# A change to a kernel

A Trainium2 kernel in raw Bass for eight cores. Each change is traced through the code before it is run; then its result is given, and at the end why.

## The inputs

From the reference program:

~~~python
D_MODEL = 1024
BATCH = 8
SEQ = 2048
DEPTH = 2
N_A_LAYERS = DEPTH // 2
N_B_LAYERS = DEPTH - N_A_LAYERS
D_FF = 2816
LRU_WIDTH = D_MODEL
LRU_BLOCKS = 4
LRU_BLOCK_WIDTH = LRU_WIDTH // LRU_BLOCKS
CONV_WIDTH = 4
RG_C = 8.0
N_HEADS = 8
QK_DIM = 64
V_DIM = 2 * QK_DIM
KV_WIDTH = N_HEADS * (2 * QK_DIM + V_DIM)
ROPE_THETA = 10000.0
Q_BLOCK = 128
EPS = 1e-6
kernel_name = "yoco_hawk_diffattn_macaron"
def setup_inputs(seed: int = 0) -> dict:
    key = jax.random.key(seed)
    ks = jax.random.split(key, 32)
    f32 = jnp.float32
    nrm = lambda k, shape, fan_in: jax.random.normal(k, shape, f32) * (fan_in ** -0.5)
    gain = lambda k, shape: 1.0 + 0.02 * jax.random.normal(k, shape, f32)
    small = lambda k, shape: 0.01 * jax.random.normal(k, shape, f32)
    R = LRU_WIDTH
    u = jax.random.uniform(ks[14], (N_A_LAYERS, R), f32, 0.9, 0.999)
    a0 = u ** (1.0 / RG_C)
    rg_lambda = jnp.log(a0) - jnp.log1p(-a0)
    return {
        "x": jax.random.normal(ks[0], (BATCH, SEQ, D_MODEL), f32),
        "ffn1_norm": gain(ks[1], (DEPTH, D_MODEL)),
        "ffn1_w_in": nrm(ks[2], (DEPTH, D_MODEL, 2 * D_FF), D_MODEL),
        "ffn1_w_out": nrm(ks[3], (DEPTH, D_FF, D_MODEL), D_FF),
        "mix_norm": gain(ks[4], (DEPTH, D_MODEL)),
        "ffn2_norm": gain(ks[5], (DEPTH, D_MODEL)),
        "ffn2_w_in": nrm(ks[6], (DEPTH, D_MODEL, 2 * D_FF), D_MODEL),
        "ffn2_w_out": nrm(ks[7], (DEPTH, D_FF, D_MODEL), D_FF),
        "rg_w_in": nrm(ks[8], (N_A_LAYERS, D_MODEL, 2 * R), D_MODEL),
        "rg_b_in": small(ks[9], (N_A_LAYERS, 2 * R)),
        "rg_conv_w": nrm(ks[10], (N_A_LAYERS, CONV_WIDTH, R), CONV_WIDTH),
        "rg_conv_b": small(ks[11], (N_A_LAYERS, R)),
        "rg_gate_w": nrm(ks[12], (N_A_LAYERS, LRU_BLOCKS, LRU_BLOCK_WIDTH, 2 * LRU_BLOCK_WIDTH), LRU_BLOCK_WIDTH),
        "rg_gate_b": small(ks[13], (N_A_LAYERS, LRU_BLOCKS, 2 * LRU_BLOCK_WIDTH)),
        "rg_lambda": rg_lambda,
        "rg_w_out": nrm(ks[15], (N_A_LAYERS, R, D_MODEL), R),
        "rg_b_out": small(ks[16], (N_A_LAYERS, D_MODEL)),
        "kv_norm": gain(ks[17], (D_MODEL,)),
        "w_kv": nrm(ks[18], (D_MODEL, KV_WIDTH), D_MODEL),
        "diff_w_q": nrm(ks[19], (N_B_LAYERS, D_MODEL, N_HEADS * 2 * QK_DIM), D_MODEL),
        "diff_lambda": 0.1 * jax.random.normal(ks[20], (N_B_LAYERS, 4, QK_DIM), f32),
        "diff_subln": gain(ks[21], (N_B_LAYERS, V_DIM)),
        "diff_w_o": nrm(ks[22], (N_B_LAYERS, N_HEADS * V_DIM, D_MODEL), N_HEADS * V_DIM),
        "final_norm": gain(ks[23], (D_MODEL,)),
    }
~~~

## The kernel

This version passes the check below. Parts that the changes do not touch are left out, as marked.

~~~python
import math
from contextlib import ExitStack
import numpy as np
import ml_dtypes
import concourse.bass as bass
import concourse.mybir as mybir
from concourse.bass_utils import run_bass_kernel_spmd
F32 = mybir.dt.float32
BF16 = mybir.dt.bfloat16
AF = mybir.ActivationFunctionType
ALU = mybir.AluOpType
AX = mybir.AxisListType
T = 2048
D = 1024
KD = 8
FF = 2816
NFF = 22
NB = 512
NTB = 4
EPS = 1e-6
# ... lines 21 to 38 left out
FGROUPS = [[0, 1, 2, 3], [4, 5, 6, 7, 8], [9, 10, 11, 12, 13], [14, 15, 16, 17], [18, 19, 20, 21]]
# ... lines 40 to 42 left out
GAINS = [("ffn1_norm0",), ("mix_norm0",), ("ffn2_norm0",), ("ffn1_norm1",), ("mix_norm1",),
         ("ffn2_norm1",), ("final_norm",)]
class Count:
    def __init__(self, sem, step=1):
        self.sem = sem
        self.step = step
        self.n = 0
        self.at = {}
    def up(self, name):
        self.n += self.step
        self.at[name] = self.n
        return self.sem, self.step
# ... lines 55 to 57 left out
class Queue:
    def __init__(self, eng, counting):
        self.eng = eng
        self.counting = counting
        self.seen = {}
        self.held = None
    def wait_ge(self, count, name):
        if self.counting:
            return
        v = count.at[name]
        if self.seen.get(count, 0) >= v:
            return
        self.seen[count] = v
        if self.held is not None:
            self.eng.wait_ge(*self.held)
        self.held = (count.sem, v)
    def go(self, ins):
        if self.held is not None:
            ins._wait_ge(*self.held)
            self.held = None
        return ins
    def end(self):
        if self.held is not None:
            self.eng.wait_ge(*self.held)
# ... lines 82 to 160 stand in the diff
                yield "ca", 0, 0
# ... lines 162 to 176 stand in the diff
    yield "xe", 0, 3, 6
    yield "ca", 0, 2
    yield "cv", 0, 3
# ... lines 180 to 185 left out
    for i in range(NHALF):
        j = i + 1
        more = j < NHALF
        tb = i // 2 - 1
# ... lines 190 to 218 left out
        yield "gb", i, 3, last
        yield "ge", i, 3, last
# ... lines 221 to 232 stand in the diff
        yield "ex", i, 0
        if more:
# ... lines 235 to 265 left out
        if out:
            yield "oe", tb, 6, 7
            yield "oe", tb, 7, 6
# ... lines 269 to 278 stand in the diff
            yield "xm", j + 1, 0, 0
            yield "xm", j + 1, 1, 1
# ... lines 281 to 286 left out
            if i % 2:
                yield "gb", j, 1, 7
# ... lines 289 to 296 stand in the diff
    out = []
    for kind, which in kinds:
# ... lines 299 to 305 left out
class Filler:
    def __init__(self, units, banks):
        self.units = list(units)
        self.banks = banks
        self.now = None
        self.n = 0
        self.credit = 0.0
        self.between = []
# ... lines 314 to 345 left out
    def flush(self):
        for st in self.emit(1e9):
            yield st
        self.credit = 0.0
def kv_order():
    yield ("rope",)
# ... lines 352 to 366 stand in the diff
    for st in f.flush():
        yield st
    yield ("ones1",)
    todo = []
# ... lines 371 to 375 left out
    for i in range(n):
# ... lines 377 to 383 left out
        if i + 1 < n:
            if ASTEPS[i + 1][0] != p:
                for st in f.flush():
                    yield st
            yield "s", i + 1
# ... lines 389 to 396 stand in the diff
        if p == 3 and (hd, qb, kt) == (0, 2, 0):
            for m in FGROUPS[0]:
# ... lines 399 to 402 left out
        for due, st in [t for t in todo if t[0] <= i]:
# ... lines 404 to 407 left out
        todo = [t for t in todo if t[0] > i]
# ... lines 409 to 413 left out
    for due, st in todo:
# ... lines 415 to 417 left out
            yield st
    held, f.between = f.between, []
# ... lines 420 to 427 stand in the diff
    for st in late:
        yield st
    for st in f.flush():
        yield st
BLOCKS = []
# ... lines 433 to 440 left out
def build_program():
    nc = bass.Bass("TRN2", target_bir_lowering=False)
    def dram_in(name, shape, dt=F32):
        return nc.dram_tensor(name, list(shape), dt, kind="ExternalInput").ap()
    xT = dram_in("xT", [D, T])
    cvec_d = dram_in("cvec", [128, NCV])
# ... lines 447 to 453 stand in the diff
    rg_w_out = dram_in("rg_w_out", [1, D, D])
    w_pair = {k: dram_in(n, [4, 128, KD, 256]) for k, n in (("Q", "wq_pairs"), ("K", "wk_pairs"), ("V", "wv_pairs"))}
# ... lines 456 to 458 left out
    with ExitStack() as es:
        es.enter_context(nc.allow_low_precision("bf16 matmul operands, fp32 accumulation"))
        def region(name, nbytes):
            return es.enter_context(nc.sbuf_tensor(name, [128, nbytes // 4], F32))[:]
# ... lines 463 to 480 left out
        def PS(i, a=0, b=NB):
            return PSUM[:, i * NB + a:i * NB + b]
        def cv(name, c=0, n=1):
            return CVB[:, CV[name] + c:CV[name] + c + n]
# ... lines 485 to 490 stand in the diff
        HT2 = view(R1, 0, F32, (KD, T))
        XN0 = view(R1, 0, BF16, (KD, T))
        XN2 = view(R0, 0, BF16, (KD, T))
        XC = view(R1, 32768, BF16, (KD, T))
# ... lines 495 to 500 left out
        def root(k, tb):
            return ROOT3[tb] if k == 3 else ROOT5[tb % 2] if k == 5 else RSTD[tb % 2]
        G = view(R2, 0, BF16, (5, T))
        WIN_A = [view(R2, 20480 + i * 4096, BF16, (2, KD, 128)) for i in range(4)]
        WIN_B = [view(R1, 32768 + i * 4096, BF16, (2, KD, 128)) for i in range(4)]
        WIN_OF = [WIN_A, WIN_B, WIN_A, WIN_A]
        WOUT = [view(R2, 36864 + i * 2048, BF16, (D,)) for i in range(10)]
        OUTS = [view(R0, 32768 + i * 16384, F32, (KD, NB)) for i in range(2)]
# ... lines 509 to 518 left out
        HG = [view(R2, o, BF16, (NB,)) for o in (1024, 2048, 3072, 5120, 6144, 7168, 14336, 15360)]
        ROPE = view(R2, 0, F32, (2, T))
        XST = [view(R2, 16384 + i * 1024, BF16, (NB,)) for i in range(4)]
        WP = {"Q": view(R2, 20480, BF16, (KD, 256)), "K": view(R2, 24576, BF16, (KD, 256)),
              "V": view(R2, 28672, BF16, (KD, 256))}
        VVB = [view(R2, 32768, BF16, (16, 2, 130)), view(R0, 32768, BF16, (16, 2, 130))]
        KTB = [view(R2, 41088, BF16, (2, T)), view(R0, 41088, BF16, (2, T))]
        QTB = [view(R2, 49280, BF16, (2, T)), view(R0, 49280, BF16, (2, T))]
        PT = [view(R2, 57472 + i * 2048, BF16, (2, NB)) for i in range(3)]
        TT4 = [view(R2, 63616 + i * 2048, F32, (NB,)) for i in range(5)]
        DLAM = view(R2, 71808, F32, (256,))
        OP = view(R2, 73856, F32, (4, 128))
        SQF = view(R0, 57472, F32, (4, 128))
        OSB = view(R0, 59520, F32, (8, 129))
        ONB = [view(R0, 63680, BF16, (4, 128)), view(R2, 75904, BF16, (4, 128))]
        OT = view(R0, 0, BF16, (8, T))
        WO = view(R2, 0, BF16, (KD, D))
        WOF = [view(R2, 20480 + i * 4096, F32, (D,)) for i in range(2)]
# ... lines 537 to 543 stand in the diff
        wri_v = rg_w_in[0].rearrange("(kc p) n -> p kc n", p=128)
        counters = []
        def counter(name, step=1):
            counters.append(Count(es.enter_context(nc.semaphore(name)), step))
            return counters[-1]
        cvec_in, c16_in, rope_in, dlam_in = (counter(n, 16) for n in ("cvec_in", "c16_in", "rope_in", "dlam_in"))
        x_in = [counter("x_in%d" % i, 16) for i in range(NTB + 1)]
        win_in = [counter("win_in%d" % i, 16) for i in range(4)]
# ... lines 552 to 559 left out
        stored = [counter("stored%d" % i, 16) for i in range(2)]
        squared, summed, logged, rooted, normed = (counter(n) for n in ("squared", "summed", "logged", "rooted", "normed"))
        up, gated, mixed, down, added = (counter(n) for n in ("up", "gated", "mixed", "down", "added"))
        setup = counter("setup")
# ... lines 564 to 571 left out
        proj_ps, v_sb, turned, rot = (counter(n) for n in ("proj_ps", "v_sb", "turned", "rot"))
# ... lines 573 to 575 left out
        def walk():
            for name in STAGES:
# ... lines 578 to 584 left out
                    for st in rg_order():
                        yield st
# ... lines 587 to 609 stand in the diff
                return q.go(e.matmul(out, lhsT, rhs, start=first, stop=final, skip_group_check=shared))
            def fill(bank, count, name):
                if emptied[bank]:
                    q.wait_ge(*emptied[bank])
                emptied[bank] = (count, name)
# ... lines 615 to 627 stand in the diff
                    WIN = WIN_OF[s]
                    XN = XN2 if s == 3 else XN0
# ... lines 630 to 659 stand in the diff
                    _, i, c, bank = st
                    ch = 4 * (i % 2) + c
                    q.wait_ge(wri_in[1], 0)
                    fill(bank, gelued, (i, c))
                    for kc in range(KD):
                        ins = matmul(PS(bank), WRB[:, kc, ch * 128:(ch + 1) * 128], XN0[:, kc, ts(i // 2)], kc == 0, kc == KD - 1)
                    ins.then_inc(*gate_ps.up((i, c)))
                elif what == "gt":
# ... lines 668 to 671 left out
                    for half in range(2):
                        bank = 2 + 2 * jj + half
                        fill(bank, acts if half else opened, ("r", i, c) if half else (i, c))
                        for kk in range(2):
                            lo = half * 256 + jj * 128
                            ins = matmul(PS(bank), WRG[:, n, kk, lo:lo + 128], XCB[kk], kk == 0, kk == 1)
# ... lines 678 to 726 left out
                elif what == "pv":
# ... lines 728 to 741 left out
                    for t, mp in order:
# ... lines 743 to 749 left out
                        ins = matmul(PS(bank, (a % 3) * 129, (a % 3) * 129 + 129), PT[i % 3][:, mp, t * 128:(t + 1) * 128],
                                     VVB[p % 2][:, kt, hd, 0:129], opens, kt == 4 * qb + t, True)
                    ins.then_inc(*pv_ps.up(i))
                elif what == "turn":
# ... lines 754 to 756 left out
                    for t in range(4):
                        ins = q.go(e.transpose(PTR[bank][:, t, :], ONB[BLOCKS.index(b) % 2][:, t, :], IDENT))
                    ins.then_inc(*tr_ps.up(b))
            q.end()
        def scalar(e, counting):
            q = Queue(e, counting)
            pair = 0
            def act(out, in_, func, bias=0.0, scale=1.0):
# ... lines 765 to 806 stand in the diff
                    _, s, m, tb = st
                    q.wait_ge(up, (s, m, tb))
                    if s == 1 and m < 2 and tb == 0:
                        q.wait_ge(scanned, (NHALF - 2, 1 + m))
                    act(SG[pair], PS(2 * pair), AF.Silu).then_inc(*gated.up((s, m, tb)))
# ... lines 812 to 906 left out
        def vector(e, counting):
# ... lines 908 to 911 left out
            held = {}
# ... lines 913 to 917 left out
            def stt(out, in0, s, in1, op0, op1):
                return q.go(e.scalar_tensor_tensor(out, in0, s, in1, op0, op1))
            def tensor_tensor(out, in0, in1, op):
                return q.go(e.tensor_tensor(out, in0, in1, op))
            q.wait_ge(cvec_in, 0)
# ... lines 923 to 929 stand in the diff
                        q.wait_ge(up, ({1: 0, 3: 1, 4: 2}[k], NFF - 1, tb))
                    elif k == 2:
                        q.wait_ge(gate_ps, (2 * tb + 1, 3))
                    elif k == 5:
                        q.wait_ge(proj_ps, ("O", tb, KD - 1))
                    elif k == 6:
                        if tb == 0:
                            q.wait_ge(pv_ps, len(ASTEPS) - 1)
# ... lines 938 to 952 stand in the diff
                    j = FGROUPS[gi].index(m)
                    q.wait_ge(gated, (s, m, tb))
                    if gi:
                        q.wait_ge(down, (s, gi - 1, KD - 1, tb))
                        if s == 2 and gi == 1:
                            q.wait_ge(normed, (3, 3, "kv_norm", KD - 1))
                    elif s == 1:
                        if tb == 0:
                            if m < 2:
# ... lines 962 to 985 stand in the diff
                    tensor_scalar(dv("hgb", 0, 16), cv("rg_gate_b", 0, 16), 0.5, None, ALU.mult)
                    q.go(e.memset(dv("hist", 0, 24), 0.0))
                    q.go(e.memset(dv("hst", 0, 8), 0.0)).then_inc(*setup.up(0))
# ... lines 989 to 1020 left out
                elif what == "oe":
                    _, tb, mo, bank = st
                    q.wait_ge(down, ("r", tb, mo))
                    stt(HT0[:, mo, ts(tb)], PS(bank), cv("rg_b_out", mo), HT0[:, mo, ts(tb)], ALU.add, ALU.add).then_inc(*added.up(("r", tb, mo)))
                elif what == "rope":
                    q.wait_ge(down, final_down(2, NTB - 1))
                    q.go(e.memset(VVB[0][:, :, :, 128:129], 1.0)).then_inc(*ones_set.up(0))
                elif what == "ones1":
                    for tb in range(NTB):
                        q.wait_ge(spilled[tb], 0)
                    q.go(e.memset(VVB[1][:, :, :, 128:129], 1.0)).then_inc(*ones_set.up(1))
                elif what == "lambda":
# ... lines 1033 to 1038 stand in the diff
                    q.wait_ge(lam, "products")
                    for i in range(2):
                        ins = q.go(e.tensor_reduce(dv("lam_s", i), lp[:, 64 * i:64 * i + 64], AX.X, ALU.add))
                    ins.then_inc(*lam.up("sums"))
# ... lines 1043 to 1047 left out
                elif what == "done":
                    _, unit, bank = st
                    if unit[0] == "O":
                        _, tb, mo = unit
# ... lines 1052 to 1054 left out
                    elif unit[0] != "V":
# ... lines 1056 to 1060 left out
                        q.wait_ge(proj_ps, unit)
                        if held.get("rot"):
                            q.wait_ge(rot, held["rot"])
# ... lines 1064 to 1070 stand in the diff
                            tensor_tensor(tc, PS(bank), sinr, ALU.mult).then_inc(*turned.up(unit))
                            held["half"] = (ta, tc)
                        else:
                            tensor_tensor(ta, PS(bank), sinr, ALU.mult)
                            tensor_tensor(tc, PS(bank), cosr, ALU.mult).then_inc(*turned.up(unit))
# ... lines 1076 to 1116 left out
                    tensor_tensor(SQF, OP, OP, ALU.mult).then_inc(*epi.up(("sq", b)))
# ... lines 1118 to 1135 left out
        def gpsimd(e, counting):
            q = Queue(e, counting)
            for st in walk():
                what = st[0]
                if what == "win":
# ... lines 1141 to 1143 left out
                    else:
                        if s == 1:
                            q.wait_ge(x_ps, (NHALF - 1, 3))
                        elif s == 3:
                            q.wait_ge(wo_sb, 7)
# ... lines 1149 to 1155 stand in the diff
                        q.wait_ge(down, (s, GROUP_OF[m - 10], KD - 1, NTB - 1))
                    elif s == 1 and m == 0:
                        q.wait_ge(down, ("r", NTB - 1, KD - 1))
                    elif s == 2 and m == 0:
                        q.wait_ge(down, final_down(1, NTB - 1))
# ... lines 1161 to 1209 left out
                elif what == "s":
# ... lines 1211 to 1213 left out
                    if j >= 0:
                        for mp in range(2):
                            c0 = 128 * j
                            q.wait_ge(probs, (i, mp))
                            q.go(e.tensor_tensor(PT[i % 3][:, mp, c0:c0 + 128], PT[i % 3][:, mp, c0:c0 + 128], TRI, ALU.mult)).then_inc(*masked.up((i, mp)))
            q.end()
        def sync(e, counting):
            q = Queue(e, counting)
            xx = 0
            q.go(e.dma_start(out=CVB, in_=cvec_d)).then_inc(*cvec_in.up(0))
            q.go(e.dma_start(out=C16, in_=c16_d.rearrange("p (a b) -> p a b", a=3))).then_inc(*c16_in.up(0))
# ... lines 1225 to 1242 stand in the diff
                    q.go(e.dma_start(out=ROPE, in_=rope_d.rearrange("p (a t) -> p a t", a=2))).then_inc(*rope_in.up(0))
                elif what == "done" and st[1][0] in "KQ" and st[1][3] == 1:
# ... lines 1245 to 1247 left out
                    dst = (KTB if kind == "K" else QTB)[p % 2]
# ... lines 1249 to 1254 left out
                    for hf in range(2):
                        for hm in range(4):
                            q0 = (hm % 2) * 64 + hf * 32
                            ins = q.go(e.dma_start(out=dst[q0:q0 + 32, hm // 2, ts(tb)], in_=XST[2 * x + hf][hm * 32:hm * 32 + 32, :]))
                            ins.then_inc(*rot_in[x].up((kind, p, tb)))
                            rot_in[x].at[(kind, p)] = rot_in[x].n
                elif what == "reload":
# ... lines 1262 to 1265 left out
                    q.wait_ge(proj_ps, ("K", 3, NTB - 1, 1))
                    q.go(e.dma_start(out=HT2[:, :, ts(tb)], in_=hs_d[tb])).then_inc(*reloaded[tb].up(0))
                elif what == "wo":
                    hh = st[1]
                    if hh >= 2:
                        q.wait_ge(wo_sb, hh - 2)
# ... lines 1272 to 1279 stand in the diff
        for c in counters:
            c.n = 0
# ... lines 1282 to 1298 left out
def _host_consts():
# ... lines 1300 to 1308 left out
    kk = np.arange(128)[:, None]
    qq = np.arange(128)[None, :]
    c16[:, 2, :] = (qq >= kk).astype(np.float32)
    return rope, c16.reshape(128, 384).astype(ml_dtypes.bfloat16)
# ... lines 1313 to 1318 stand in the diff
        vec = np.asarray(vec, dtype=np.float32).reshape(-1)
        n = vec.shape[0] // 128
# ... lines 1321 to 1334 left out
def run(inputs, cores=8, trace=False):
# ... lines 1336 to 1341 left out
    w_kv = np.asarray(inputs["w_kv"], dtype=np.float32).reshape(D, 8, 256)
    wv = np.ascontiguousarray(w_kv[:, :, 128:256]).reshape(KD, 128, 4, 256)
# ... lines 1344 to 1352 stand in the diff
        "rg_w_out": np.ascontiguousarray(inputs["rg_w_out"], dtype=np.float32),
        "wq_pairs": _pair_cols(inputs["diff_w_q"][0]),
# ... lines 1355 to 1370 left out
~~~

## The check

Each version is built for the chip and then run in the instruction-level simulator with its race detector on. The run must end, and the outputs must be finite and agree with the reference within bounds. A version can fail by a data race, a semaphore race, a deadlock, NaN or inf, wrong values, a read of memory that it has not written, or a refusal by the build. The simulator fills memory that was never written with NaN and refuses most reads of bytes that still belong to an earlier tile.

## Change 1, to the kernel above

~~~diff
--- before.py
+++ after.py
@@ -82,79 +82,157 @@
             self.held = None
 IN_NORM = {0: 0, 1: 2, 2: 3, 3: 5}
 OUT_NORM = {0: 1, 1: 3, 2: 4, 3: 6}
+LAST = len(FGROUPS) - 1
+HALVES = (4, 5)
+def width(tb):
+    return NB if tb < NTB else NB // 2
+def n2(k, tb, lo=0, hi=KD):
+    return [("n2", k, tb, c) for c in range(lo, hi)]
+def norm1(k, tb, bank=7):
+    for c in range(KD):
+        yield "sq", k, tb, c
+    for c in range(KD):
+        yield "nm", k, tb, c, bank
+    yield "rt", k, tb, bank
+def late_norm(k, tb, bank=7):
+    return n2(k, tb - 1, 4, 6) + [("nm", k, tb, c, bank) for c in range(5, KD)] + [("rt", k, tb, bank)] + n2(k, tb - 1, 6, 8)
+def laid(steps, side, kinds, each):
+    side = list(side)
+    for st in steps:
+        yield st
+        if st[0] in kinds:
+            for _ in range(each):
+                if side:
+                    yield side.pop(0)
+    for st in side:
+        yield st
+class Banks:
+    def __init__(self, banks):
+        self.banks = banks
+        self.n = 0
+    def next(self):
+        self.n += 1
+        return self.banks[self.n % len(self.banks)]
+def ffn_head(s):
+    k = IN_NORM[s]
+    first = FGROUPS[0]
+    if s == 0:
+        for st in norm1(0, 0):
+            yield st
+        for st in n2(0, 0):
+            yield st
+        for tb in range(1, NTB):
+            early = tb > 1
+            yield "up", 0, first[0], tb - 1
+            if not early:
+                yield "up", 0, first[1], 0
+            for c in range(4):
+                yield "sq", 0, tb, c
+            yield "up", 0, first[1 if early else 2], tb - 1
+            for c in range(4):
+                yield "nm", 0, tb, c, 7
+                yield "sq", 0, tb, c + 4
+            for c in range(4, KD):
+                yield "nm", 0, tb, c, 7
+            yield "rt", 0, tb, 7
+            if early:
+                yield "up", 0, first[2], tb - 1
+            for st in n2(0, tb):
+                yield st
+            yield "up", 0, first[3], tb - 1
+        for m in first:
+            yield "up", 0, m, NTB - 1
+        return
+    units = [("up", s, m, tb) for tb in range(NTB) for m in first if tb or s not in (1, 2) or m >= 3 - s]
+    if s == 1:
+        side = [("nm", 2, 3, c, 7) for c in range(5, KD)] + [("rt", 2, 3, 7)] + n2(2, 2) + n2(2, 3)
+    elif s == 2:
+        side = late_norm(3, 3) + n2(3, 3) + [("kv", tb, c) for tb in range(NTB) for c in range(KD)]
+    else:
+        side = n2(5, 2) + [("sq", 5, 3, c) for c in range(4)]
+        for c in range(4):
+            side += [("nm", 5, 3, c, 7), ("sq", 5, 3, c + 4)]
+        side += [("nm", 5, 3, c, 7) for c in range(4, KD)] + [("rt", 5, 3, 7)] + n2(5, 3)
+    for st in laid(units, side, ("up",), 3 if s < 3 else 5):
+        yield st
 def ffn_order(s):
-    k = IN_NORM[s]
     if s < 3:
-        for m in FGROUPS[0] if s != 1 else ():
+        for m in FGROUPS[0] if s == 0 else ():
             yield "win", s, m
         for m in FGROUPS[0]:
             yield "wout", s, m
-    if s == 0:
-        for st in norm1(0, 0):
-            yield st
-        yield "n2", 0, 0
-        for st in norm1(0, 1):
-            yield st
-    for tb in range(NTB):
-        for m in FGROUPS[0]:
-            if (s, tb) != (1, 0) or m >= 2:
-                yield "up", s, m, tb
-        if s == 0:
-            if tb < 3:
-                yield "n2", 0, tb + 1
-            if tb < 2:
-                for st in norm1(0, tb + 2):
-                    yield st
-        elif tb == 0:
-            yield "n2", k, 2
-            for st in norm1(k, 3):
-                yield st
-        elif tb == 1:
-            yield "n2", k, 3
-        if s == 2 and tb:
-            for t in ((), (0,), (1, 2), (3,))[tb]:
-                yield "kv", t
+    for st in ffn_head(s):
+        yield st
+    banks = Banks([4, 5, 6])
     for m in (4, 5, 6):
         yield "win", s, m
-    for gi, grp in enumerate(FGROUPS):
-        final = gi == len(FGROUPS) - 1
+    for gi, grp in enumerate(FGROUPS[:LAST]):
         for m in grp if gi else ():
             if m + 3 < NFF:
                 yield "win", s, m + 3
-            for tb in range(NTB) if not final else ():
+            for tb in range(NTB):
                 yield "up", s, m, tb
-        if not final:
-            for m in FGROUPS[gi + 1]:
-                yield "wout", s, m
-            for mo in range(KD):
-                for tb in range(NTB):
-                    yield "down", s, gi, mo, tb
-            continue
-        if s == 0:
-            yield ("rg_weights",)
-        k = OUT_NORM[s]
-        for tb in range(NTB):
+        for m in FGROUPS[gi + 1]:
+            yield "wout", s, m
+        for mo in range(KD):
+            for tb in range(NTB):
+                yield "down", s, gi, mo, tb, banks.next()
+    for st in ffn_end(s):
+        yield st
+def ffn_end(s):
+    k = OUT_NORM[s]
+    grp = FGROUPS[LAST]
+    banks = Banks([4, 5] if s == 0 else [4, 5, 6])
+    for m in grp:
+        if m + 3 < NFF:
+            yield "win", s, m + 3
+        yield "up", s, m, 0
+    if s == 1:
+        for m in FGROUPS[0]:
+            yield "win", 2, m
+    if s == 0:
+        yield ("rg_weights",)
+        yield ("setup",)
+    for tb in range(NTB):
+        more = tb + 1 < NTB
+        if more:
+            yield "up", s, grp[0], tb + 1
+        if (s, tb) == (0, 2):
+            yield "xm", 0, 0, 6
+        if s == 3 and not more:
+            for st in closing():
+                yield st
+            return
+        if s == 1 and not more:
+            yield "up", 2, FGROUPS[0][0], 0
+        for mo in range(KD):
+            yield "down", s, LAST, mo, tb, banks.next()
+            yield "sq", k, tb, mo
+            if mo >= 3:
+                yield "nm", k, tb, mo - 3, 7
+        if more:
+            yield "up", s, grp[1], tb + 1
             if tb:
-                yield "sq", k, tb - 1
-            yield "up", s, grp[0], tb
-            if (s, tb) == (0, 3):
-                yield "xm", 0, 0, 6
-            yield "up", s, grp[1], tb
-            if tb:
-                yield "n1", k, tb - 1, 7
-            if (s, tb) == (0, 1):
-                yield ("setup",)
-            if tb >= 2:
-                yield "n2", k, tb - 2
-            if (s, tb) == (0, 3):
+                for st in n2(k, tb - 1, 4, 6):
+                    yield st
+            yield "nm", k, tb, 5, 7
+            if (s, tb) == (0, 2):
                 yield "hi", 0, 0
                 yield "xe", 0, 0, 6
                 yield "cv", 0, 0
                 yield "hi", 0, 1
                 yield "xm", 0, 1, 6
-            for m in grp[2:]:
-                yield "up", s, m, tb
-            if (s, tb) == (0, 3):
+            yield "up", s, grp[2], tb + 1
+            if tb:
+                for st in n2(k, tb - 1, 6, 8):
+                    yield st
+            yield "nm", k, tb, 6, 7
+            yield "nm", k, tb, 7, 7
+            yield "rt", k, tb, 7
+            yield "up", s, grp[3], tb + 1
+            for st in n2(k, tb, 0, 4):
+                yield st
+            if (s, tb) == (0, 2):
                 yield "xe", 0, 1, 6
                 yield "cv", 0, 1
                 yield "hi", 0, 2
@@ -162,15 +240,38 @@
                 yield "ca", 0, 1
                 yield "xm", 0, 2, 6
                 yield "xe", 0, 2, 6
-            for mo in range(KD):
-                yield "down", s, gi, mo, tb
-def norm1(k, tb, bank=7):
-    yield "sq", k, tb
-    yield "n1", k, tb, bank
+def closing():
+    a, b = HALVES
+    for mo in range(KD):
+        yield "down", 3, LAST, mo, a, 4 + mo % 2
+        if mo % 2:
+            yield "n2", 6, NTB - 2, 4 + mo // 2
+        yield "sq", 6, a, mo
+        if mo >= 3:
+            yield "nm", 6, a, mo - 3, 7
+    for mo in range(KD):
+        yield "down", 3, LAST, mo, b, 4 + mo % 2
+        if mo < 3:
+            yield "nm", 6, a, mo + 5, 7
+        if mo == 2:
+            yield "rt", 6, a, 7
+        yield "sq", 6, b, mo
+        if mo >= 3:
+            yield "nm", 6, b, mo - 3, 6
+        if mo >= 4:
+            for st in n2(6, a, 2 * mo - 8, 2 * mo - 6):
+                yield st
+    for c in range(5, KD):
+        yield "nm", 6, b, c, 6
+    yield "rt", 6, b, 6
+    for st in n2(6, b):
+        yield st
 NHALF = 2 * NTB
 def rg_order():
     yield "gt", 0, 0
     yield "gt", 0, 1
+    for st in late_norm(1, 3):
+        yield st
     yield "cv", 0, 2
     yield "hi", 0, 3
     yield "xm", 0, 3, 6
@@ -221,12 +322,9 @@
         if out:
             yield "om", tb, 0, 7
             yield "om", tb, 1, 6
-        if i == 0:
-            yield "n2", 1, 1
-        elif i in (1, 3):
-            yield "n2", 1, 2 + i // 2
-        elif i in (5, 7):
-            yield "n2", 2, i // 2 - 2
+        if i in (1, 5, 7):
+            for st in n2(1, 3) if i == 1 else n2(2, i // 2 - 2):
+                yield st
         if out:
             yield "oe", tb, 0, 7
             yield "om", tb, 2, 7
@@ -269,10 +367,7 @@
         if i == 6:
             for m in FGROUPS[0]:
                 yield "win", 1, m
-        if i == 1:
-            for st in norm1(1, 3):
-                yield st
-        elif i % 2:
+        if i % 2 and i > 1:
             for st in norm1(2, i // 2 - 1):
                 yield st
         if j + 1 < NHALF:
@@ -289,8 +384,11 @@
     yield "up", 1, 0, 0
     yield "up", 1, 1, 0
     for mo in range(KD):
-        yield "om", 3, mo, 6 + mo % 2
-        yield "oe", 3, mo, 6 + mo % 2
+        yield "om", 3, mo, 4 + mo % 3
+        yield "oe", 3, mo, 4 + mo % 3
+        yield "sq", 2, 3, mo
+        if mo >= 3:
+            yield "nm", 2, 3, mo - 3, 7
 ASTEPS = [(p, hd, qb, kt) for p in range(3) for hd in range(2) for qb in range(NTB) for kt in range(4 * qb + 4)]
 ASTEPS += [(3, hd, qb, kt) for qb in range(NTB) for hd in range(2) for kt in range(4 * qb + 4)]
 def proj_units(p, kinds):
@@ -352,15 +450,11 @@
     for kind in ("V", "K", "Q"):
         yield "w", kind, 0
     f = Filler(proj_units(0, [("V", range(12))])[:-1], [0, 1, 2, 3])
-    for st in f.flush():
-        yield st
-    yield "n2", 4, 2
-    for st in norm1(4, 3):
+    for st in laid(f.flush(), late_norm(4, 3) + n2(4, 3), ("done",), 2):
         yield st
     f = Filler(proj_units(0, [("K", range(NTB))]), [0, 1, 2, 3])
     for st in f.flush():
         yield st
-    yield "n2", 4, 3
 def attn_order():
     yield ("lambda",)
     f = Filler(proj_units(0, [("Q", range(NTB)), ("V", range(12, 16))]), [0, 1, 2, 3])
@@ -389,8 +483,8 @@
         for st in f.emit((9.0 if kt == 0 else 1.7) if p < 3 else (4.0 if kt == 0 else 1.5)):
             wo = wo or st == ("free", "Q", 3)
             yield st
-            if st[0] == "n1":
-                todo.append((i + 3, ("n2", 5, st[2])))
+            if st[0] == "rt":
+                todo += [(i + 3, step) for step in n2(5, st[2])]
         if (wo or p == 3) and hh < 8:
             yield "wo", hh
             hh += 1
@@ -420,8 +514,8 @@
     late = []
     for st in f.flush():
         yield st
-        if st[0] == "n1":
-            late.append(("n2", 5, st[2]))
+        if st[0] == "rt":
+            late += n2(5, st[2])
     f.between = held
     for st in f.emit(4 * KD):
         yield st
@@ -447,7 +541,7 @@
     rope_d = dram_in("rope", [128, 2 * T])
     dlam_d = dram_in("dlam", [128, 256])
     c16_d = dram_in("c16", [128, 384], BF16)
-    ffn_w_in = {"ffn1": dram_in("ffn1_w_in", [2, D, 2 * FF]), "ffn2": dram_in("ffn2_w_in", [2, D, 2 * FF])}
+    ffn_w_in = {"ffn1": dram_in("ffn1_w_in", [2, NFF, 128, 2 * KD * 128]), "ffn2": dram_in("ffn2_w_in", [2, NFF, 128, 2 * KD * 128])}
     ffn_w_out = {"ffn1": dram_in("ffn1_w_out", [2, FF, D]), "ffn2": dram_in("ffn2_w_out", [2, FF, D])}
     rg_w_in = dram_in("rg_w_in", [1, D, 2 * D])
     rg_gate_w = dram_in("rg_gate_w", [1, 4, 256, 512])
@@ -485,6 +579,8 @@
         def dv(name, c=0, n=1):
             return DVB[:, DV[name] + c:DV[name] + c + n]
         def ts(tb):
+            if tb >= NTB:
+                return slice(T - NB + (tb - NTB) * NB // 2, T - NB // 2 + (tb - NTB) * NB // 2)
             return slice(tb * NB, (tb + 1) * NB)
         ONESM, IDENT, TRI = C16[:, 0, :], C16[:, 1, :], C16[:, 2, :]
         HT0 = view(R0, 0, F32, (KD, T))
@@ -537,7 +633,7 @@
         PTR = {b: view(PSUM, b * 2048, BF16, (4, 128)) for b in (6, 7)}
         xT_v = xT.rearrange("(c p) t -> p c t", p=128)
         outT_v = outT.rearrange("(c p) t -> p c t", p=128)
-        w_in_v = [ffn_w_in["ffn%d" % w][l].rearrange("(kc p) (two m n) -> p two kc m n", p=128, two=2, m=NFF)
+        w_in_v = [ffn_w_in["ffn%d" % w][l]
                   for w, l in ((1, 0), (2, 0), (1, 1), (2, 1))]
         w_out_v = [ffn_w_out["ffn%d" % w][l].rearrange("(m p) n -> p m n", p=128)
                    for w, l in ((1, 0), (2, 0), (1, 1), (2, 1))]
@@ -587,23 +683,25 @@
                 else:
                     for st in attn_order():
                         yield st
-            yield "n2", 6, 2
-            for st in norm1(6, 3):
-                yield st
-            yield "n2", 6, 3
         def before(k, tb):
+            if tb == HALVES[0]:
+                return (k, NTB - 2)
             return (k, tb - 1) if tb else (k - 1, NTB - 1)
         def chunk_before(i, c):
             return (i, c - 1) if c else (i - 1, 3)
         def final_down(s, tb):
-            return (s, len(FGROUPS) - 1, KD - 1, tb)
+            return (s, LAST, KD - 1, tb)
+        def whole(tb):
+            return min(tb, NTB - 1)
+        def out_cols(tb):
+            lo = (tb - NTB) * NB // 2 if tb >= NTB else 0
+            return slice(lo, lo + width(tb))
         def h_final(k, tb, c):
             if k == 2 or k == 5:
                 return ("r" if k == 2 else "o", tb, c)
             return "f", {1: 0, 3: 1, 4: 2, 6: 3}[k], len(FGROUPS) - 1, c, tb
         def tensor(e, counting):
             q = Queue(e, counting)
-            po = 0
             pair = 0
             emptied = {i: () for i in range(8)}
             def matmul(out, lhsT, rhs, first, final, shared=False):
@@ -615,13 +713,14 @@
             q.wait_ge(c16_in, 0)
             for st in walk():
                 what = st[0]
-                if what == "n1":
-                    _, k, tb, bank = st
+                if what == "nm":
+                    _, k, tb, c, bank = st
                     sq = SQ5 if k == 5 else SQ
-                    fill(bank, logged, (k, tb))
-                    for c in range(KD):
-                        q.wait_ge(squared, (k, tb, c))
-                        matmul(PS(bank), ONESM, sq[c % 4], c == 0, c == KD - 1).then_inc(*summed.up((k, tb, c)))
+                    n = width(tb)
+                    if c == 0:
+                        fill(bank, logged, (k, tb))
+                    q.wait_ge(squared, (k, tb, c))
+                    matmul(PS(bank, 0, n), ONESM, sq[c % 4][:, 0:n], c == 0, c == KD - 1).then_inc(*summed.up((k, tb, c)))
                 elif what == "up":
                     _, s, m, tb = st
                     k = IN_NORM[s]
@@ -630,30 +729,28 @@
                     pp = pair
                     pair = 1 - pair
                     q.wait_ge(win_in[m % 4], (s, m))
-                    q.wait_ge(normed, (k, tb, GAINS[k][0], KD - 1))
                     for half in range(2):
                         fill(2 * pp + half, mixed, (s, m, tb))
                         for kc in range(KD):
+                            q.wait_ge(normed, (k, tb, GAINS[k][0], kc))
                             ins = matmul(PS(2 * pp + half), WIN[m % 4][:, half, kc, :], XN[:, kc, ts(tb)], kc == 0, kc == KD - 1)
                     ins.then_inc(*up.up((s, m, tb)))
                 elif what == "down":
-                    _, s, gi, mo, tb = st
+                    _, s, gi, mo, tb, bank = st
                     grp = FGROUPS[gi]
-                    bank = 4 + po % 2
-                    po += 1
                     fill(bank, added, ("f", s, gi, mo, tb))
                     for j, m in enumerate(grp):
                         q.wait_ge(wout_in[m % 10], (s, m))
-                        q.wait_ge(mixed, (s, m, tb))
-                        ins = matmul(PS(bank), WOUT[m % 10][:, mo * 128:(mo + 1) * 128], G[:, j, ts(tb)], j == 0, j == len(grp) - 1)
+                        q.wait_ge(mixed, (s, m, whole(tb)))
+                        ins = matmul(PS(bank, 0, width(tb)), WOUT[m % 10][:, mo * 128:(mo + 1) * 128], G[:, j, ts(tb)], j == 0, j == len(grp) - 1)
                     ins.then_inc(*down.up((s, gi, mo, tb)))
                 elif what == "xm":
                     _, i, c, bank = st
                     ch = 4 * (i % 2) + c
                     q.wait_ge(wri_in[0], 0)
-                    q.wait_ge(normed, (1, i // 2, "mix_norm0", KD - 1))
                     fill(bank, hist_out, (i, c))
                     for kc in range(KD):
+                        q.wait_ge(normed, (1, i // 2, "mix_norm0", kc))
                         ins = matmul(PS(bank), WRX[:, kc, ch * 128:(ch + 1) * 128], XN0[:, kc, ts(i // 2)], kc == 0, kc == KD - 1)
                     ins.then_inc(*x_ps.up((i, c)))
                 elif what == "gb":
@@ -765,42 +862,38 @@
                 return q.go(e.activation(out, in_, func, bias=bias, scale=scale))
             for st in walk():
                 what = st[0]
-                if what == "sq" or what == "n1":
-                    k, tb = st[1:3]
+                if what == "sq":
+                    _, k, tb, c = st
                     HT = HT2 if k >= 5 else HT0
                     sq = SQ5 if k == 5 else SQ
-                    if what == "sq" and tb == 0:
+                    if tb == 0 and c == 0:
                         if k == 5:
                             q.wait_ge(turned, ("Q", 3, NTB - 1, 1))
                             for r in rot_in:
                                 q.wait_ge(r, ("Q", 3))
                         elif k == 6:
                             q.wait_ge(pv_ps, len(ASTEPS) - 1)
-                    for c in range(4) if what == "sq" else range(4, KD):
-                        if k:
-                            q.wait_ge(added, h_final(k, tb, c))
-                        else:
-                            q.wait_ge(x_in[4 if (tb, c // 4) == (0, 1) else tb], 0)
-                        if c >= 4:
-                            q.wait_ge(summed, (k, tb, c - 4))
-                        elif (k, tb) != (0, 0):
-                            q.wait_ge(summed, before(k, tb) + (c + 4,))
-                        act(sq[c % 4], HT[:, c, ts(tb)], AF.Square).then_inc(*squared.up((k, tb, c)))
-                    if what == "sq":
-                        continue
-                    bank = st[3]
-                    out = root(k, tb)
+                    if k:
+                        q.wait_ge(added, h_final(k, tb, c))
+                    else:
+                        q.wait_ge(x_in[4 if (tb, c // 4) == (0, 1) else tb], 0)
+                    if c >= 4:
+                        q.wait_ge(summed, (k, tb, c - 4))
+                    elif (k, tb) != (0, 0):
+                        q.wait_ge(summed, before(k, tb) + (c + 4,))
+                    act(sq[c % 4][:, 0:width(tb)], HT[:, c, ts(tb)], AF.Square).then_inc(*squared.up((k, tb, c)))
+                elif what == "rt":
+                    _, k, tb, bank = st
+                    out = root(k, tb)[:, 0:width(tb)]
                     q.wait_ge(summed, (k, tb, KD - 1))
                     if (k, tb) > (0, 1):
                         kk, t2 = (k, tb - 2) if tb >= 2 else (k - 1, tb + 2)
-                        q.wait_ge(normed, (kk, t2, GAINS[kk][0], KD - 1))
+                        q.wait_ge(normed, (kk, 1 if t2 == NTB - 1 and k == 6 else t2, GAINS[kk][0], KD - 1))
                     if k == 3 and tb >= 2:
                         q.wait_ge(down, (1, 2, KD - 1, NTB - 1))
                     elif k == 4:
                         q.wait_ge(normed, (3, tb % 2, "kv_norm", KD - 1))
-                        if tb == 3:
-                            q.wait_ge(rot, ("K", 0, NTB - 1))
-                    act(out, PS(bank), AF.Ln, bias=EPS).then_inc(*logged.up((k, tb)))
+                    act(out, PS(bank, 0, width(tb)), AF.Ln, bias=EPS).then_inc(*logged.up((k, tb)))
                     q.wait_ge(logged, (k, tb))
                     act(out, out, AF.Exp, scale=-0.5).then_inc(*rooted.up((k, tb)))
                 elif what == "up":
@@ -923,7 +1016,7 @@
             for st in walk():
                 what = st[0]
                 if what == "n2":
-                    _, k, tb = st
+                    _, k, tb, c = st
                     HT = HT2 if k >= 5 else HT0
                     q.wait_ge(rooted, (k, tb))
                     if k in (1, 3, 4):
@@ -938,15 +1031,16 @@
                             q.wait_ge(tr_ps, BLOCKS[-1])
                             q.wait_ge(on_sb, BLOCKS[-1])
                         if tb >= 2:
-                            q.wait_ge(stored[tb % 2], tb - 2)
-                    for c in range(KD):
-                        dst = OUTS[tb % 2][:, c, :] if k == 6 else (XN2 if k == 5 else XN0)[:, c, ts(tb)]
-                        stt(dst, HT[:, c, ts(tb)], cv(GAINS[k][0], c), root(k, tb), ALU.mult, ALU.mult).then_inc(*normed.up((k, tb, GAINS[k][0], c)))
+                            q.wait_ge(stored[whole(tb) % 2], whole(tb) - 2)
+                    if k == 6:
+                        dst = OUTS[whole(tb) % 2][:, c, out_cols(tb)]
+                    else:
+                        dst = (XN2 if k == 5 else XN0)[:, c, ts(tb)]
+                    stt(dst, HT[:, c, ts(tb)], cv(GAINS[k][0], c), root(k, tb)[:, 0:width(tb)], ALU.mult, ALU.mult).then_inc(*normed.up((k, tb, GAINS[k][0], c)))
                 elif what == "kv":
-                    tb = st[1]
+                    _, tb, c = st
                     q.wait_ge(up, (1, NFF - 1, NTB - 1))
-                    for c in range(KD):
-                        stt(XC[:, c, ts(tb)], HT0[:, c, ts(tb)], cv("kv_norm", c), root(3, tb), ALU.mult, ALU.mult).then_inc(*normed.up((3, tb, "kv_norm", c)))
+                    stt(XC[:, c, ts(tb)], HT0[:, c, ts(tb)], cv("kv_norm", c), root(3, tb), ALU.mult, ALU.mult).then_inc(*normed.up((3, tb, "kv_norm", c)))
                 elif what == "up":
                     _, s, m, tb = st
                     gi = GROUP_OF[m]
@@ -962,24 +1056,23 @@
                                 q.wait_ge(gates_ps, (NHALF - 1, 3))
                             else:
                                 q.wait_ge(down, ("r", NTB - 1, KD - 1))
-                    elif s and m == 0 and tb == 0:
-                        q.wait_ge(down, (s - 1, len(FGROUPS) - 1, KD - 1, NTB - 1))
-                        if s == 3:
-                            q.wait_ge(proj_ps, ("O", 3, KD - 1))
+                    elif s == 2:
+                        q.wait_ge(down, final_down(1, tb))
+                    elif s == 3 and m == 0 and tb == 0:
+                        q.wait_ge(proj_ps, ("O", 3, KD - 1))
                     if s == 3 and gi == 1:
                         q.wait_ge(summed, (5, 3, KD - 1))
                     tensor_tensor(G[:, j, ts(tb)], SG[pair], PS(2 * pair + 1), ALU.mult).then_inc(*mixed.up((s, m, tb)))
                     pair = 1 - pair
                 elif what == "down":
-                    _, s, gi, mo, tb = st
+                    _, s, gi, mo, tb, bank = st
                     HT = HT2 if s == 3 else HT0
                     q.wait_ge(down, (s, gi, mo, tb))
                     if gi:
-                        q.wait_ge(added, ("f", s, gi - 1, mo, tb))
+                        q.wait_ge(added, ("f", s, gi - 1, mo, whole(tb)))
                     elif s == 2:
                         q.wait_ge(normed, (3, tb, "kv_norm", KD - 1))
-                    stt(HT[:, mo, ts(tb)], PS(4 + (held.setdefault("po", 0)) % 2), 0.5, HT[:, mo, ts(tb)], ALU.mult, ALU.add).then_inc(*added.up(("f", s, gi, mo, tb)))
-                    held["po"] += 1
+                    stt(HT[:, mo, ts(tb)], PS(bank, 0, width(tb)), 0.5, HT[:, mo, ts(tb)], ALU.mult, ALU.add).then_inc(*added.up(("f", s, gi, mo, tb)))
                 elif what == "setup":
                     q.wait_ge(expd, 1)
                     tensor_scalar(dv("c8h", 0, 8), dv("tmp", 0, 8), -4.0, None, ALU.mult)
@@ -1033,6 +1126,7 @@
                     lp = TT4[0]
                     q.wait_ge(normed, (4, NTB - 1, "mix_norm1", KD - 1))
                     q.wait_ge(turned, ("K", 0, NTB - 1, 1))
+                    q.wait_ge(rot, ("K", 0, NTB - 1))
                     q.wait_ge(dlam_in, 0)
                     tensor_tensor(lp[:, 0:64], DLAM[:, 0:64], DLAM[:, 64:128], ALU.mult)
                     tensor_tensor(lp[:, 64:128], DLAM[:, 128:192], DLAM[:, 192:256], ALU.mult).then_inc(*lam.up("products"))
@@ -1064,7 +1158,7 @@
                         if half == 0:
                             if unit == ("K", 0, 0, 0):
                                 q.wait_ge(mixed, (2, NFF - 1, NTB - 1))
-                                q.wait_ge(normed, (4, 1, "mix_norm1", KD - 1))
+                                q.wait_ge(normed, (4, NTB - 1, "mix_norm1", KD - 1))
                             if unit == ("Q", 0, 0, 0):
                                 q.wait_ge(lam, "sums")
                             tensor_tensor(ta, PS(bank), cosr, ALU.mult)
@@ -1149,7 +1243,7 @@
                             q.wait_ge(pv_ps, LAST_OF[(5, NTB - 1)])
                         if s:
                             q.wait_ge(win_in[m % 4], (s - 1, m + 20 if m < 2 else m + 16))
-                    q.go(e.dma_start(out=WIN_OF[s][m % 4], in_=w_in_v[s][:, :, :, m, :])).then_inc(*win_in[m % 4].up((s, m)))
+                    q.go(e.dma_start(out=WIN_OF[s][m % 4], in_=w_in_v[s][m].rearrange("p (a b c) -> p a b c", a=2, b=KD))).then_inc(*win_in[m % 4].up((s, m)))
                 elif what == "wout":
                     _, s, m = st
                     if m >= 10:
@@ -1225,18 +1319,19 @@
             for h in range(2):
                 q.go(e.dma_start(out=HT0[:, 4 * h:4 * h + 4, 0:NB], in_=xT_v[:, 4 * h:4 * h + 4, 0:NB])).then_inc(*x_in[4 * h].up(0))
             for tb in range(1, NTB):
+                q.wait_ge(win_in[tb if tb > 1 else 0], (0, tb if tb > 1 else 0))
                 q.go(e.dma_start(out=HT0[:, :, ts(tb)], in_=xT_v[:, :, ts(tb)])).then_inc(*x_in[tb].up(0))
             for st in walk():
                 what = st[0]
-                if what == "n2" and st[1] == 4:
+                if what == "n2" and st[1] == 4 and st[3] == KD - 1:
                     tb = st[2]
                     for c in range(KD):
                         q.wait_ge(added, h_final(4, tb, c))
                     q.go(e.dma_start(out=hs_d[tb], in_=HT0[:, :, ts(tb)])).then_inc(*spilled[tb].up(0))
-                elif what == "n2" and st[1] == 6:
-                    tb = st[2]
-                    q.wait_ge(normed, (6, tb, "final_norm", KD - 1))
-                    q.go(e.dma_start(out=outT_v[:, :, ts(tb)], in_=OUTS[tb % 2])).then_inc(*stored[tb % 2].up(tb))
+                elif what == "n2" and st[1] == 6 and st[3] % 4 == 3:
+                    _, _, tb, c = st
+                    q.wait_ge(normed, (6, tb, "final_norm", c))
+                    q.go(e.dma_start(out=outT_v[:, c - 3:c + 1, ts(tb)], in_=OUTS[whole(tb) % 2][:, c - 3:c + 1, out_cols(tb)])).then_inc(*stored[whole(tb) % 2].up(tb))
                 elif what == "rope":
                     q.wait_ge(down, final_down(2, NTB - 1))
                     q.go(e.dma_start(out=DLAM, in_=dlam_d)).then_inc(*dlam_in.up(0))
@@ -1272,8 +1367,8 @@
                     else:
                         q.wait_ge(proj_ps, ("Q", 3, NTB - 1, 1))
                     q.go(e.dma_start(out=WOF[hh % 2], in_=w_o[0][hh * 128:(hh + 1) * 128, :])).then_inc(*wof_in[hh % 2].up(hh))
-            for tb in range(NTB):
-                q.wait_ge(stored[tb % 2], tb)
+            for tb in (0, 1, 2) + HALVES:
+                q.wait_ge(stored[whole(tb) % 2], tb)
             q.end()
         for program in (tensor, scalar, vector, gpsimd, sync):
             program(Blank(), True)
@@ -1313,6 +1408,9 @@
 def _pair_cols(w):
     w = np.asarray(w, dtype=np.float32).reshape(KD, 128, 4, 2, 2, 2, 32)
     return np.ascontiguousarray(w.transpose(2, 1, 0, 5, 3, 4, 6)).reshape(4, 128, KD, 256)
+def _column_blocks(w):
+    w = np.asarray(w, dtype=np.float32).reshape(2, KD, 128, 2, NFF, 128)
+    return np.ascontiguousarray(w.transpose(0, 4, 2, 3, 1, 5)).reshape(2, NFF, 128, 2 * KD * 128)
 def _pack_cvec(inp):
     cv = np.zeros((128, NCV), dtype=np.float32)
     def put(name, vec):
@@ -1344,9 +1442,9 @@
     shared = {
         "cvec": cvec, "rope": rope, "c16": c16,
         "dlam": np.ascontiguousarray(np.broadcast_to(np.asarray(inputs["diff_lambda"][0], dtype=np.float32).reshape(1, 256), (128, 256))),
-        "ffn1_w_in": np.ascontiguousarray(inputs["ffn1_w_in"], dtype=np.float32),
+        "ffn1_w_in": _column_blocks(inputs["ffn1_w_in"]),
         "ffn1_w_out": np.ascontiguousarray(inputs["ffn1_w_out"], dtype=np.float32),
-        "ffn2_w_in": np.ascontiguousarray(inputs["ffn2_w_in"], dtype=np.float32),
+        "ffn2_w_in": _column_blocks(inputs["ffn2_w_in"]),
         "ffn2_w_out": np.ascontiguousarray(inputs["ffn2_w_out"], dtype=np.float32),
         "rg_w_in": np.ascontiguousarray(inputs["rg_w_in"], dtype=np.float32),
         "rg_gate_w": np.ascontiguousarray(inputs["rg_gate_w"], dtype=np.float32),
~~~

### Trace

1. The diff, hunk by hunk.
- Schedule generators: the norm splits into per-chunk `sq`, `nm`, `n2` and one `rt` per block. New `ffn_head`, `ffn_end`, `closing`, `late_norm`; `HALVES = (4, 5)` are two 256-column halves of time block 3.
- `rg_order`: `late_norm(1, 3)` at the start; the last `om` banks become `4 + mo % 3`; `sq`/`nm` of norm 2 join the tail.
- `kv_order`/`attn_order`: norm (4,3) moves under the V units; `rt` replaces `n1`.
- `ts`, `width`, `out_cols`: columns of the halves.
- `ffn*_w_in`: host blocks, one per m.
- tensor: `nm` per chunk, down's bank taken from the step, waits on `normed` per kc.
- scalar: `sq` and `rt` apart; the `rot` wait moves to vector's `lambda`.
- vector: `n2`, `kv` per chunk, G waits for s == 2, down by bank.
- gpsimd: the `win` source. sync: x loads paced by `win_in`; output stores in two DMAs per block; final waits over `(0, 1, 2) + HALVES`.

2. Weight layout. `_column_blocks` reshapes to (l, kc, p, two, m, n) and transposes `(0, 4, 2, 3, 1, 5)` to (l, m, p, two, kc, n). The DMA reads `[128, 2048]` as `a=2, b=KD`, so the tile is (two, kc, 128), as `WIN` is indexed in `up`. It closes.

3. Norm chain in `ffn_end`, tb 0. Each mo: down, `sq` mo, and from mo 3 `nm` mo-3. `sq` 4 waits on `summed` 0, issued at mo 3; `sq` 7 waits on `summed` 3, issued at mo 6. After mo 7 `nm` 0..4 are issued, and 5, 6, 7 follow among the ups, then `rt`. At tb 1 `sq` 0 waits on `summed` of tb 0 chunk 4. For tb 3, `late_norm` supplies `nm` 5..7, `rt`, and `n2` chunks 4..7 of tb 2. Each chunk appears once and each producer precedes its waiter on the other queue.

4. `ffn_head`. For s=0, tb=1: up, up, four `sq`, up, then `nm`/`sq` alternate; `sq` 4 follows `nm` 0. s=1: 14 units, three side steps each; the 20 side steps end in unit 7, while tb 3 starts at unit 11. s=2: `n2(3, 3)` is side steps 9..16, done by unit 6, while tb 3 starts at unit 12. s=3: 33 side steps at five per unit end in unit 7, and tb 3 starts at unit 13. No PE wait stands ahead of its producer's inputs.

5. Early `up 2, m=0, tb=0` inside `ffn_end(1)`. Are its weights loaded and G free? `win 2, m` is issued after `win 1, 21`; the win handler waits on (1,20), (1,21), (1,18), (1,19) for m 0..3. The s=2 tiles are WIN_A, those of s=1 are WIN_B. G waits on `final_down(1, tb)`, whose downs for tb 0 are already issued. `units` skips m=0 at tb 0 for s=2, so there is no double up. It closes.

6. PSUM banks. Every fill goes through `emptied[bank]`, and the vector drain takes `bank` from the same step. For s=0 the end uses 4 and 5, leaving 6 to `xm`. In `closing`, downs use 4 and 5, norm (6,4) uses 7 and norm (6,5) uses 6; bank 6's last fill is a group-4 down that `added` covers. It closes.

7. `closing` norms. `before(6, 4)` is (6,2) and `before(6, 5)` is (6,4). `sq(6,5,0)` needs `summed(6,4,4)`, issued at mo 7 of the first half; chunks 1..3 need 5..7, issued at mo 0..2. `rt(6,4)` writes RSTD[0] after `normed(6,2,7)`; `rt(6,5)` writes RSTD[1] after `normed(6,1,7)`, through `1 if t2 == NTB - 1 and k == 6`. Down of a half reads G columns inside block 3 after `mixed(s, m, whole(tb))`. It closes.

8. The moved `rot` wait. Does a rotary temporary overwrite a live RSTD? Norm (4,3) now precedes the K units; K(0,0,0) waits on `normed (4, NTB - 1, ...)` before its first `ta`. `lambda` waits on `rot ("K", 0, NTB - 1)` before it writes `TT4[0]`. The views of `ta` and RSTD are left out, but the waits match the new order.

9. sync's x pacing. For tb=1 the wait is win_in[0] >= 16, for tb=2 win_in[2] >= 16, for tb=3 win_in[3] >= 16. Could a second load on win_in[2] also be in flight? The load of (0,6) reuses the slot that `up (0,2,3)` reads, and that needs x block 3, issued after these waits. It closes, as far as the left-out reuse wait guards the slot.

10. Hidden: the rg weight DMA's waits and the `xe`/`cv` buffers. `xm 0,0` still follows `up 18, tb 3` and precedes `up 19, tb 3`, as before; it now precedes the downs of tb 2. The printed lines do not show a conflict.

11. Output semaphores. Each block does two DMAs, at c=3 and c=7, both `.then_inc(*stored[whole(tb) % 2].up(tb))`. stored[0]: tb 0 to 32, tb 2 to 64. stored[1]: tb 1 to 32, half 4 to 64, half 5 to 96. `at` holds the last value per name, so vector waits at tb 2 on stored[0] >= 32 and at half 4 on stored[1] >= 32; both need all outstanding DMAs of that semaphore, and the next stores follow from those waits.

12. Half 5. Vector's wait is `stored[whole(tb) % 2], whole(tb) - 2`, which is stored[1] at tb 1, value 32 again, and `seen` drops it. The halves write different columns of OUTS[1], so data is safe. But nothing makes half 5's stores wait for half 4's: sync waits only on `normed (6, 5, ..., 3)` and `(.., 7)`. Four DMAs can be in flight on stored[1], carrying it from 32 to 96.

13. Is there a wait at a middle value? The ending loop `for tb in (0, 1, 2) + HALVES` makes sync wait on stored[1] >= 64 for half 4 and then >= 96. `Queue.wait_ge` emits the held 64 wait separately before it holds 96. At that 64 the increments may be 4a+4b, or 4a+5a, or others: the Trainium skill's DMA page states that completion is not FIFO per issuing engine and that two in-flight DMAs sharing a semaphore can fill each other's count. Before the change, tb 3's store on stored[1] followed vector's wait for tb 1, so each value had one origin. Now 64 does not.

14. Effect. The later wait at 96 covers all four stores, so the outputs are complete and the values right. The fault is only that the 64 wait can be met by different increments, which the check names as a failure. Whether the detector orders same-queue DMA completions is not shown.

15. Forecast: the arithmetic, banks and schedule close. The one fault in printed lines is the stored[1] >= 64 wait with half 5's stores unordered against half 4's; it is present on every schedule that reaches the end. A semaphore race is the likelier result, with a pass if the detector takes one queue's completions as ordered.

Verdict before the run: it fails with a semaphore race (chance of passing: 42 in 100).

### Result

The version failed with a semaphore race.

~~~text
SemaphoreRace: SP (I-20398) waits for semaphore $143 stored1 >= 64, which can be met by SP (I-20391) (incremented it to 48), SP (I-20392) (incremented it to 64) and also by SP (I-20393) (incremented it to 80), SP (I-20394) (incremented it to 96): on hardware the wait may pass after either.
~~~

## Trying a fix

Step 13 found it: I-20398 is the closing loop's wait on stored1 >= 64 for half 4; I-20391 and I-20392 are half 4's stores, I-20393 and I-20394 half 5's. The repair drops that middle wait; 96 counts all four, and the waits at 32 stay ordered.

~~~diff
--- before.py
+++ after.py
@@ -1368,5 +1368,5 @@
                         q.wait_ge(proj_ps, ("Q", 3, NTB - 1, 1))
                     q.go(e.dma_start(out=WOF[hh % 2], in_=w_o[0][hh * 128:(hh + 1) * 128, :])).then_inc(*wof_in[hh % 2].up(hh))
-            for tb in (0, 1, 2) + HALVES:
+            for tb in (0, 1, 2) + HALVES[1:]:
                 q.wait_ge(stored[whole(tb) % 2], tb)
             q.end()
~~~

The last wait on stored[1] stays >= 96, its total, so no increment is left uncounted. The waits at 32 are safe, because the stores of block 2 and of the halves follow vector's own waits at 32. Both totals, 64 and 96, are still awaited, so every output lands before the end. No count or buffer changes. The remaining risk is a data race or a wrong value that the first report hid, in the left-out lines or the half-block norms. Chance of passing: 85 in 100.

The patched version passed the check.

The pass confirms that this wait was the only thing the check objected to; the patched version was not run on a chip. The patch only quiets the check: it removes the one wait that different stores could meet and adds no order. The last wait on `stored[1]` was already >= 96 before the patch, so the program ends under the same condition as before. It gives up nothing of the change: half 5's stores may still overlap half 4's, and the wait at 96 still covers them.

## Why change 1 failed

The rule, for a wait that counts DMA increments, is that an increment which the wait does not count is safe only when it is ordered after the wait or after the increments that the wait counted. The message applies it, and the Trainium skill's DMA page, as step 13 says, supports that DMAs in flight on one semaphore can fill each other's count.

On a chip the dropped wait could pass early, but the wait for the full total still follows before the program ends, so by the code only the checker objects.

The trace in hindsight. The forecast before the run was right. Steps 11 to 13 decided it, and they hold. The doubt in step 14, whether the detector takes completions of one queue as ordered, is settled for this wait: in judging which stores can meet it, it does not.

The counts of step 4 hold: for `s == 1` the list drops m 0 and 1 of block 0, leaving 14 units, and the side list is 3 + 1 + 8 + 8 = 20 steps, which end in unit 7, while block 3 starts at unit 11.

Steps 8, 9 and 10 rest partly on left-out lines. The patched version keeps the code they discuss, and its pass shows no conflict there in the simulator.

To carry over. When a change splits one DMA store into several on a shared semaphore, check each wait below that semaphore's final total: every store that can add to the count must be among those the wait counts, or be ordered after the wait or after the stores that it counts.
